# A change to a kernel

A Trainium2 kernel in raw Bass. Each change is traced through the code before it is run; then its result is given, and at the end why.

## The inputs

From the reference program:

~~~python
D_MODEL = 1024
BATCH = 1
SEQ = 512
DEPTH = 1
CHUNK = 64
Q_BLOCK = 128
SB_HEADS = 8
SB_HEAD_DIM = 64
SB_WIDTH = SB_HEADS * SB_HEAD_DIM
RET_HEADS = 4
RET_KEY_DIM = 128
RET_VALUE_DIM = 128
RET_QK_WIDTH = RET_HEADS * RET_KEY_DIM
RET_V_WIDTH = RET_HEADS * RET_VALUE_DIM
D_FF = 4 * D_MODEL
RMS_EPS = 1e-6
GN_EPS = 1e-5
ROPE_BASE = 10000.0
SPLIT_SIZES = (SB_WIDTH, SB_WIDTH, SB_WIDTH,
               RET_QK_WIDTH, RET_QK_WIDTH, RET_V_WIDTH, RET_V_WIDTH,
               D_MODEL, D_MODEL)
SPLIT_POINTS = tuple(int(p) for p in np.cumsum(SPLIT_SIZES)[:-1])
W_IN_COLS = int(sum(SPLIT_SIZES))
kernel_name = "sandwich_macaron_stickbreak_retention_hybrid"
_drawn_inputs = setup_inputs
def setup_inputs(seed: int = 0) -> dict:
    key = jax.random.key(seed)
    ks = jax.random.split(key, 20)
    def dense(k, fan_in, fan_out):
        return jax.random.normal(k, (DEPTH, fan_in, fan_out), jnp.float32) * fan_in ** -0.5
    def gain(k):
        return 1.0 + 0.02 * jax.random.normal(k, (DEPTH, D_MODEL), jnp.float32)
    return {
        "x": jax.random.normal(ks[0], (BATCH, SEQ, D_MODEL), jnp.float32),
        "g_ffn1_pre": gain(ks[1]),
        "g_ffn1_post": gain(ks[2]),
        "w_ffn1_gate": dense(ks[3], D_MODEL, D_FF),
        "w_ffn1_up": dense(ks[4], D_MODEL, D_FF),
        "w_ffn1_down": dense(ks[5], D_FF, D_MODEL),
        "g_mix_pre": gain(ks[6]),
        "w_in": dense(ks[7], D_MODEL, W_IN_COLS),
        "w_proj_sb": dense(ks[8], SB_WIDTH, D_MODEL),
        "w_proj_ret": dense(ks[9], RET_V_WIDTH, D_MODEL),
        "w_out": dense(ks[10], D_MODEL, D_MODEL),
        "g_mix_post": gain(ks[11]),
        "g_ffn2_pre": gain(ks[12]),
        "g_ffn2_post": gain(ks[13]),
        "w_ffn2_gate": dense(ks[14], D_MODEL, D_FF),
        "w_ffn2_up": dense(ks[15], D_MODEL, D_FF),
        "w_ffn2_down": dense(ks[16], D_FF, D_MODEL),
    }
def setup_inputs(seed=0):
    import zlib
    import numpy as np
    out = dict(_drawn_inputs(seed))
    spreads = {}
    factors = {'g_ffn1_pre': 2.904,
     'g_ffn1_post': 4.391,
     'g_mix_post': 11.022,
     'g_ffn2_pre': 19.849,
     'g_ffn2_post': 33.831}
    for name, (base, spread) in spreads.items():
        noise = np.random.default_rng([zlib.crc32(name.encode()), seed]).standard_normal(out[name].shape)
        drawn = base * np.exp(spread * noise) if base else spread * noise
        out[name] = __import__('jax').numpy.asarray(drawn.astype(out[name].dtype))
    for name, factor in factors.items():
        out[name] = (out[name] * factor).astype(out[name].dtype)
    return out
~~~

## The kernel

This version passes the check below. Parts that the changes do not touch are left out, as marked.

~~~python
from contextlib import ExitStack
import numpy as np
import concourse.bass as bass
from concourse import mybir
ALU = mybir.AluOpType
ACT = mybir.ActivationFunctionType
F32 = mybir.dt.float32
F32R = mybir.dt.float32r
P = 128
T = 512
D = 1024
KD = D // P
TT = T // P
FF = 4096
NF = FF // P
SBH, SBD = 8, 64
RH, RD = 4, 128
PAIRS = SBH * SBD // P
RMS_EPS, GN_EPS = 1e-6, 1e-5
ARENA = 212832
UNIT = KD * P
SLOTS = 4
AHEAD = 2
HALF = T // 2
KH = KD // 2
PRODUCTS = 7
NG = NF // 2
PE_ORDER = (1, 2, 6, 7, 5, 4, 3)
SPLIT_ORDER = (1, 2, 7, 6, 5, 4, 3)
DOWN_ORDER = (1, 7, 6, 4, 5, 2, 3)
DOWN_UNITS = 8
CHUNKS = 4
LEFT = 3
PLACE = {7: 0, 5: 1, 4: 2, 3: 3, 1: 4, 2: 5, 6: 6}
RAW11, RAW21, RAW12, RAW22 = range(4)
FIRST_SPLITS = ((RAW11, 0, UNIT), (RAW21, 0, UNIT // 2), (RAW21, UNIT // 2, UNIT // 2), (RAW12, 0, UNIT // 2),
                (RAW12, UNIT // 2, UNIT // 2), (RAW22, 0, UNIT // 2), (RAW22, UNIT // 2, UNIT // 2))
FIRST_FREE = {1: 5, 2: 5, 6: 6}
def made(p, m):
    return p * PRODUCTS + PE_ORDER.index(m) + 1
def splits(p, m):
    return p * PRODUCTS + SPLIT_ORDER.index(m) + 1
U_UP1 = 0
U_DOWN1 = U_UP1 + PRODUCTS * NG
U_V = U_DOWN1 + PRODUCTS * DOWN_UNITS
U_HEADS = U_V + 8
U_MERGE = U_HEADS + 5 * PAIRS
U_OUT = U_MERGE + 4 * KD
U_UP2 = U_OUT + KD
U_DOWN2 = U_UP2 + PRODUCTS * NG
U_END = U_DOWN2 + PRODUCTS * DOWN_UNITS
def raw_turn(u):
    return (u // SLOTS - (PRODUCTS - SLOTS) * NG // SLOTS * ((u >= U_DOWN1) + (u >= U_DOWN2))
            - 9 * ((u >= U_V) + (u >= U_END)))
C_QSB, C_KSB, C_VSB, C_QR, C_KR, C_VR, C_GR, C_GATE_SB, C_GATE_RET = 0, 4, 8, 12, 16, 20, 24, 28, 36
IDENT, EPS, MEAN, NEG_TRI, NEG_ONES = 0, 128, 130, 258, 386
# ... lines 57 to 62 stand in the diff
    c[:, IDENT:IDENT + P] = np.eye(P)
    c[:, MEAN:MEAN + P] = 1.0 / RD
    c[:, NEG_TRI:NEG_TRI + P] = np.where(p[:, None] >= p[None, :], -1.0, 0.0)
    c[:, NEG_ONES:NEG_ONES + P] = -1.0
    c[:, EPS] = RMS_EPS
    c[:, EPS + 1] = GN_EPS
    log_gamma = np.log(1.0 - 2.0 ** (-5.0 - np.arange(RH)))
    lag = np.arange(T)[None, :] - p[:, None]
    decay = np.where(lag[:, None] >= 0, np.exp(np.maximum(lag, 0)[:, None] * log_gamma[None, :, None]), 0.0)
    decay = (decay * RD ** -0.5).astype(np.float32)
    half = RD // 2
    inv = (np.float32(10000.0) ** (-np.arange(half, dtype=np.float32) / np.float32(half))).astype(np.float32)
    ang = (np.arange(T, dtype=np.float32)[None, :] * inv[:, None]).astype(np.float32)
    cos, sin = np.cos(ang.astype(np.float64)), np.sin(ang.astype(np.float64))
    rope = np.stack([np.concatenate([cos, cos]), np.concatenate([sin, -sin])], 1).astype(np.float32)
    return c, decay, rope
FILLS = [("q", 0), ("k", 0)]
for _p in range(PAIRS):
    FILLS += [("qr", _p), ("kr", _p)] + ([("q", _p + 1), ("k", _p + 1)] if _p + 1 < PAIRS else []) + [("g", _p)]
FILL_COL = {"q": C_QSB, "k": C_KSB, "qr": C_QR, "kr": C_KR, "g": C_GR}
SHARE = (15, 13, 11, 9, 6)
def schedule_heads():
    steps = []
    for p in range(PAIRS):
        steps += [[(p, 0, b), (p, 1, b)] for b in reversed(range(TT))]
        steps += [[(p, 2, b), (p, 2, b - 1)] for b in range(TT - 1, 0, -2)]
    fill = [("mm", f, k) for f in range(len(FILLS)) for k in range(KD)]
    fill += [("gate", j, k) for j in range(2) for k in range(KD)]
    per_pair = 12
    gn_at = {3: "a", 5: "d", 7: "e", 8: "g", 9: "f"}
    groups = []
    for n in range(per_pair * PAIRS + 12):
        step, half = n // 2, n % 2
        group = []
        if half == 0:
            if 1 <= step <= len(steps) and steps[step - 1][0][1] < 2:
                group += [("s", tile) for tile in steps[step - 1]]
            if step < len(steps):
                group += [("z", tile) for tile in steps[step]]
            if 2 <= step < len(steps) + 2:
                group += [("o", tile) for tile in steps[step - 2]]
        elif step < len(steps) and steps[step][0][1] < 2:
            group += [("split", tile) for tile in steps[step]]
        p, r = n // per_pair, n % per_pair
        if r == 11 and p < PAIRS:
            group.append(("sb_out", p))
        if p >= 1 and r in gn_at:
            group.append(("gn_" + gn_at[r], p - 1))
        groups.append(group)
    share = [SHARE[b] for b in reversed(range(TT))] + [SHARE[TT]] * (len(steps) // PAIRS - TT)
    dealt = [0]
    for n in range(len(groups)):
        dealt.append(dealt[-1] + share[n // 2 % len(share)])
    lead, last = 2 * KD + 4, per_pair * PAIRS - 6
    need = (len(FILLS) - 1) * KD
    events, at = fill[:lead], lead
    for n, group in enumerate(groups):
        events += group
        if n < last:
            upto = lead + (need - lead) * dealt[n + 1] // dealt[last]
        elif n < last + 2:
            upto = need + KD // 2 * (n + 1 - last)
        else:
            upto = need + KD + (len(fill) - need - KD) * (n - 1 - last) // (len(groups) - last - 2)
        events += fill[at:upto]
        at = upto
    return events
def chain_first(events):
    ordered, held = [], []
    split_ahead = False
    for ev in events:
        if ev[0] == "z" and ev[1][1] < 2:
            split_ahead = True
        if split_ahead and ev[0] in ("mm", "gate"):
            held.append(ev)
            continue
        ordered.append(ev)
        if ev[0] == "split" and ev[1][1] == 1:
            ordered += held
            held, split_ahead = [], False
    return ordered
def build(nc, x, gains, w_gate1, w_up1, w_down1, w_in, w_proj_sb, w_proj_ret, w_out,
          w_gate2, w_up2, w_down2, const, decay_t, rope_t, x_mid, out):
    with ExitStack() as ctx:
        base = -(-nc.sbuf_base // 32) * 32
        ctx.enter_context(nc.sbuf_tensor("arena", [P, ARENA // 4], F32))
        top = [0]
        def place(name, shape, dt=F32, at=None):
            size = -(-int(np.prod(shape[1:])) * 4 // 32) * 32
            off = top[0] if at is None else at
            if at is None:
                top[0] += size
            assert off + size <= ARENA, (name, off + size)
            return nc.alloc_sbuf_tensor_at(name, shape, dt, offset=base + off), off + size
        small_at = ARENA - 5 * 32 - 8 * P - CONST_BYTES
        cst, e = place("cst", [P, CONST_COLS], at=small_at)
        ssq, e = place("ssq", [P, 2 * TT], at=e)
        std, e = place("std", [P, 2 * TT], at=e)
        rstd, e = place("rstd", [P, 2 * TT], at=e)
        v_sum, e = place("v_sum", [P, TT, RH], at=e)
        tri, e = place("tri", [P, 2 * P], F32R, at=e)
        x_tok, _ = place("x_tok", [P, TT, D])
# ... lines 165 to 170 stand in the diff
            if i == SLOTS:
                mix_at = top[0]
            w_hi.append(place(f"w_hi{i}", [P, UNIT], F32R)[0])
# ... lines 174 to 195 stand in the diff
        a1, e1 = place("a1", [P, KD, HALF], at=e)
        m7_c, _ = place("m7_c", [P, T], at=e)
# ... lines 198 to 204 stand in the diff
                ((4, ea + 3 * UNIT * 4), (5, 2 * UNIT * 4), (6, 3 * UNIT * 4), (7, ea + 4 * UNIT * 4))]
        l_hi, l_lo, e = [], [], mix_at
        for i in range(LEFT):
            l_hi.append(place(f"l_hi{i}", [P, CHUNKS, HALF], F32R, at=e)[0])
            l_lo.append(place(f"l_lo{i}", [P, CHUNKS, HALF], F32R, at=e + UNIT * 4)[0])
            e += 2 * UNIT * 4
        assert e <= act_at
        d_m1, e = place("d_m1", [P, 2, T], at=ea)
        d_m7, e = place("d_m7", [P, 2, T], at=e)
        d_u2, e = place("d_u2", [P, 2, T], at=e)
        xn_m, e = place("xn_m", [P, 2, D], at=e)
        assert e <= small_at
        g_m, e = place("g_m", [P, 2, D], at=act_at + 2 * NG * HALF * 4)
        junk_m, e = place("junk_m", [P, D], at=e)
        quarter = NG * HALF * 4
        g_f, e = place("g_f", [P, 2, D], at=act_at + 4096)
        b22_hi, e = place("b22_hi", [P, UNIT], F32R, at=e)
        a21_hi, e = place("a21_hi", [P, KH, HALF], F32R, at=act_at + quarter + 4096)
        b22_lo, e = place("b22_lo", [P, UNIT], F32R, at=act_at + quarter + 12288)
        a21_lo, e = place("a21_lo", [P, KH, HALF], F32R, at=act_at + 2 * quarter + 4096)
        xn_f, e = place("xn_f", [P, 2, D], at=act_at + 3 * quarter + 4096)
        junk_f, e = place("junk_f", [P, D], at=e)
        assert e <= ea
# ... lines 228 to 234 stand in the diff
        gn_c, e2 = place("gn_c", [P, T], at=e2)
        cum_hi, e2 = place("cum_hi", [P, 2, 2, T - P], F32R, at=e2)
        assert e2 <= TT * D * 4
        sp, e3 = place("sp", [P, 2, T], at=region)
        wt, e3 = place("wt", [P, 4, T], at=e3)
        gn_t, e3 = place("gn_t", [P, T], at=e3)
        cum_lo, e3 = place("cum_lo", [P, 2, 2, T - P], F32R, at=e3)
        cum, e3 = place("cum", [P, 2, T - P], at=e3)
        assert e3 <= en
        v_sb, e3 = place("v_sb", [P, TT, T], at=en)
        v_r, e3 = place("v_r", [P, TT, T], at=e3)
        qk_hi, e3 = place("qk_hi", [P, 2, 2, T], F32R, at=e3)
        qk_lo, e3 = place("qk_lo", [P, 2, 2, T], F32R, at=e3)
# ... lines 248 to 254 stand in the diff
        o_r_hi, e4 = place("o_r_hi", [P, RH, T], F32R, at=e4)
        gn_l, _ = place("gn_l", [P, RH, T], at=e4)
        o_r_lo, e4 = place("o_r_lo", [P, RH, T], F32R, at=e4)
        sig, e6 = place("sig", [P, 4, T], at=region)
        tm, e6 = place("tm", [P, 2, 2, T], at=e6)
        assert e6 <= en
        m_hi, e5 = place("m_hi", [P, KD, T], F32R, at=en)
        m_lo, e5 = place("m_lo", [P, KD, T], F32R, at=e5)
        assert e5 <= oe, (e5, oe)
        ps = ctx.enter_context(nc.psum_tensor("ps", [P, 8, T], F32))
        def sem(name):
            return ctx.enter_context(nc.semaphore(name))
        raw_full = [sem(f"raw_full{i}") for i in range(SLOTS)]
        w_hi_done, w_lo_done, unit_done = sem("w_hi_done"), sem("w_lo_done"), sem("unit_done")
        ident_in, const_in, tables_in = sem("ident_in"), sem("const_in"), sem("tables_in")
        x_in = [sem(f"x_in{t}") for t in range(TT)]
        g_in = [sem(f"g_in{i}") for i in range(6)]
        y_ready, y_squared, y_std, y_rstd, y_scaled, x_done = (
            sem("y_ready"), sem("y_squared"), sem("y_std"), sem("y_rstd"), sem("y_scaled"), sem("x_done"))
        x_squared, x_std, x_rstd, xn_done, xt_done, h_hi_done, h_lo_done = (
            sem("x_squared"), sem("x_std"), sem("x_rstd"), sem("xn_done"), sem("xt_done"), sem("h_hi_done"),
            sem("h_lo_done"))
        silu_done, a_done = sem("silu_done"), sem("a_done")
        f_sum, l_hi_done, l_lo_done = sem("f_sum"), sem("l_hi_done"), sem("l_lo_done")
        r_load = [sem(f"r_load{q}") for q in range(DOWN_UNITS)]
        r_full = [sem(f"r_full{q}") for q in range(DOWN_UNITS)]
        y_squared_first, y_first = sem("y_squared_first"), sem("y_first")
        m1_in = [sem(f"m1_in{i}") for i in range(SLOTS)]
        t1_made = sem("t1_made")
        r_neg, d_copied, d_summed, y_half, m1_added = (
            sem("r_neg"), sem("d_copied"), sem("d_summed"), sem("y_half"), sem("m1_added"))
        xn_first, xt_first, hi_first, lo_first, w_head_hi, w_head_lo = (
            sem("xn_first"), sem("xt_first"), sem("hi_first"), sem("lo_first"), sem("w_head_hi"), sem("w_head_lo"))
        a1_kept, comb_done, s_hi_done, s_lo_done = sem("a1_kept"), sem("comb_done"), sem("s_hi_done"), sem("s_lo_done")
        t_done, copied, summed = sem("t_done"), sem("copied"), sem("summed")
        x_left = [sem("x_left0"), sem("x_left1")]
        v_ready, v_copied = sem("v_ready"), sem("v_copied")
        q_hi_done, q_lo_done, rope_mul, rope_done, g_copied = (
            sem("q_hi_done"), sem("q_lo_done"), sem("rope_mul"), sem("rope_done"), sem("g_copied"))
        z_ready, l_step, sp_raw, sp_ready, cum_done, s_done = (
            sem("z_ready"), sem("l_step"), sem("sp_raw"), sem("sp_ready"), sem("cum_done"), sem("s_done"))
        w_raw_done, w_masked, w_ret, o_done = sem("w_raw_done"), sem("w_masked"), sem("w_ret"), sem("o_done")
        osb_hi_done, osb_lo_done = sem("osb_hi_done"), sem("osb_lo_done")
        v_summed, v_centred = sem("v_summed"), sem("v_centred")
        x_spilled, x_early, x_back, tri_done = sem("x_spilled"), sem("x_early"), sem("x_back"), sem("tri_done")
        sp_hi_done, sp_lo_done, cum_hi_done, cum_lo_done = (
            sem("sp_hi_done"), sem("sp_lo_done"), sem("cum_hi_done"), sem("cum_lo_done"))
        gn_copied, gn_squared, gn_var, gn_std = (
            sem("gn_copied"), sem("gn_squared"), sem("gn_var"), sem("gn_std"))
        gate_abs, gate_exp, gate_ln, gate_log, gate_scaled, gate_made = (
            sem("gate_abs"), sem("gate_exp"), sem("gate_ln"), sem("gate_log"), sem("gate_scaled"), sem("gate_made"))
        gn_v, or_hi_done, or_lo_done = sem("gn_v"), sem("or_hi_done"), sem("or_lo_done")
        sig_done, tm_done, m_done, m_hi_done, m_lo_done = (
            sem("sig_done"), sem("tm_done"), sem("m_done"), sem("m_hi_done"), sem("m_lo_done"))
        out_stored = sem("out_stored")
        def wait(eng, s, value):
            if isinstance(value, int) and value <= 0:
                return
            eng.wait_ge(s, value)
        def cum_count(i):
            return 6 * (i // 8) + min(i % 8 + 1, 6) if i >= 0 else 0
        def c(col, n=P):
            return cst[:, col:col + n]
        events = schedule_heads()
        score_tiles = [e[1] for e in events if e[0] == "z"]
        sb_tiles = [t for t in score_tiles if t[1] < 2]
        ret_tiles = [t for t in score_tiles if t[1] == 2]
        o_tiles = [e[1] for e in events if e[0] == "o"]
        s_tiles = [e[1] for e in events if e[0] == "s"]
        assert o_tiles == score_tiles and s_tiles == sb_tiles
        O_SB, O_RET, FILL = 4, 5, 6
        GATE_BANK = (6, 7)
        G_PRE1, G_POST1, G_PRE_MIX, G_POST_MIX, G_PRE2, G_POST2 = range(6)
        G_TILE = (g_f[:, 0, :], g_m[:, 0, :], g_m[:, 1, :], g_f[:, 0, :], g_f[:, 1, :], g_m[:, 0, :])
        XN, JUNK = (xn_f, xn_m, xn_f), (junk_f, junk_m, junk_f)
        B_UP, B_M2, B_DOWN = (0, 1), 2, 3
        B_GATE, B_FIRST_UP = ((4, 1), (0, 1)), (2, 3)
        LAST = SLOTS
        def merge_bank(par, j):
            return ((6, 7, 0, 1), (2, 3, 4, 5))[par][j]
        def v_slot(j):
            return j + 1 if j in (4, 5) else j % SLOTS
        def half_units(stage_unit):
            return UNIT // 2 if stage_unit % 4 >= 2 else UNIT
        def unit_cols(u):
            return half_units(u - U_MERGE) if U_MERGE <= u < U_OUT else UNIT
# ... lines 341 to 348 left out
        def channels_of(half):
            return slice(half * KH, (half + 1) * KH)
# ... lines 351 to 374 left out
        def _(sp_eng):
            def load(u, slot, src, cols=UNIT):
# ... lines 377 to 385 left out
            def ffn_loads(fi, u0, wg, wu, wd, x_src):
                ud = u0 + PRODUCTS * NG
                def block(slot, p):
                    w = wg if slot in (RAW11, RAW21) else wu
                    d0 = 0 if slot in (RAW11, RAW12) else KH
                    return w.rearrange("(k p) c -> p k c", p=P)[:, d0:d0 + KH, bass.ts(p, 2 * P)]
# ... lines 392 to 417 left out
                def sum_load(m, q):
                    dst = d_sum[:, q, :].rearrange("p (g c) -> p g c", g=2)
# ... lines 420 to 446 left out
                sp_eng.wait_ge(t1_made, DOWN_UNITS * (fi + 1))
# ... lines 448 to 455 left out
                t1_used = ud + DOWN_ORDER.index(5) * DOWN_UNITS
                for q in range(SLOTS):
                    fetch(q, down_block((1, 0), q), (w_lo_done, t1_used + q + 1))
                sp_eng.wait_ge(w_lo_done, t1_used + DOWN_UNITS - 1)
                for t in (2, 3):
                    sp_eng.dma_start(x_tok[:, t, :], x_src[tok(t), :]).then_inc(x_back, 16)
                u = ud + DOWN_ORDER.index(2) * DOWN_UNITS
                for q in range(SLOTS, 2 * DOWN_UNITS):
                    fetch(q % SLOTS, down_block((1, q // DOWN_UNITS), q % DOWN_UNITS), (w_lo_done, u + q - SLOTS + 1))
# ... lines 465 to 486 left out
            with sp_eng.Fori(0, KD) as d:
                load(d * 4 + U_MERGE, 0, cols(w_in, d + C_GATE_SB))
                load(d * 4 + U_MERGE + 1, 1, cols(w_in, d + C_GATE_RET))
                load(d * 4 + U_MERGE + 2, 2, cols(w_proj_sb, d), UNIT // 2)
                load(d * 4 + U_MERGE + 3, 3, cols(w_proj_ret, d), UNIT // 2)
            sp_eng.wait_ge(x_spilled, 16 * TT)
            sp_eng.wait_ge(s_done, len(sb_tiles))
            sp_eng.wait_ge(gn_v, 2 * PAIRS)
# ... lines 495 to 512 left out
        def _(pe):
# ... lines 514 to 543 left out
            def transposed(n, t):
                pe.wait_ge(xn_done, TT * n + t + 1)
                for k in range(KD):
                    mm = pe.transpose(ps[:, tile_bank(n, t, k // KH), tok(k % KH)], XN[n][:, t % 2, k * P:(k + 1) * P],
                                      c(IDENT))
                mm.then_inc(xt_done, 1)
            def turn_identity(count):
                for _ in range(count):
                    pe.transpose(ps[:, 5, 0:P], c(IDENT), c(IDENT))
            def transposed_half(t, half):
                pe.wait_ge(xn_done if half else xn_first, t + 1)
                for k in range(KH):
                    mm = pe.transpose(ps[:, 2 * t + half, tok(k)], XN[0][:, t, (half * KH + k) * P:(half * KH + k + 1) * P],
                                      c(IDENT))
                mm.then_inc(xt_done if half else xt_first, 1)
            def first_gate_head():
                pe.wait_ge(lo_first, 2)
                wh, wl = FIRST_AT[RAW11]
                for part in range(2):
# ... lines 563 to 566 left out
                    for f in range(2):
                        o = ps[:, B_GATE[0][0], f * HALF:(f + 1) * HALF]
# ... lines 569 to 576 left out
            def blocks(bank, weights, hi, lo, first, last):
                for f in range(2):
                    o = ps[:, bank, f * HALF:(f + 1) * HALF]
                    for k in range(KH):
# ... lines 581 to 585 left out
                        mm = pe.matmul(o, wl, hi[:, k, :], start=False, stop=last and k == KH - 1,
                                       skip_group_check=True)
                return mm
            A11, A12 = (a1_hi[:, 0:KH], a1_lo[:, 0:KH]), (a1_hi[:, KH:KD], a1_lo[:, KH:KD])
            A21, A22 = (a21_hi, a21_lo), (a22_hi, a22_lo)
            def product_of(m, bank):
                stream = {1: A11, 2: A12, 3: (s4_hi, s4_lo), 4: A22, 5: (s1_hi, s1_lo), 6: (s2_hi, s2_lo),
# ... lines 593 to 663 left out
            def down_unit(fi, ud, u, tiles=(0, 1), last=False):
                ph, q = divmod(u, DOWN_UNITS)
# ... lines 666 to 677 left out
            def down(fi, u0, between):
                ud = u0 + PRODUCTS * NG
                for n in range(PRODUCTS * CHUNKS):
# ... lines 681 to 694 left out
                    if n < PRODUCTS * CHUNKS - 1:
                        for u in (2 * n, 2 * n + 1):
                            pe.wait_ge(w_lo_done, ud + u + 1)
                            down_unit(fi, ud, u, last=m in (3, 4) and u % DOWN_UNITS == DOWN_UNITS - 1
# ... lines 699 to 861 left out
            pe.wait_ge(osb_lo_done, PAIRS)
            def merge(d, par, waits, first=0):
                for j, (hi, lo, nk) in enumerate(((h_hi, h_lo, KD), (h_hi, h_lo, KD),
                                                  (o_sb_hi, o_sb_lo, PAIRS), (o_r_hi, o_r_lo, RH))):
# ... lines 866 to 925 left out
        def _(act_eng):
            act_eng.dma_start(cst[:, 0:MEAN], const[:, 0:MEAN]).then_inc(ident_in, 16)
            act_eng.preload_act_table_set("sqrt_and_others")
            def split(u, slot, turn, cols=UNIT):
# ... lines 930 to 972 left out
            def stream_hi(n, t):
                act_eng.wait_ge(xt_done, TT * n + t + 1)
                if n == 1 or t < 2:
                    o = h_hi if n == 1 else a1_hi
                    act_eng.activation(o[:, :, tok(t)], bank_pair(t).rearrange("p b (k c) -> p (b k) c", c=P), ACT.Copy
                                       ).then_inc(h_hi_done, 1)
                else:
# ... lines 980 to 983 left out
                    act_eng.activation(a22_hi[:, :, tok(t - 2)], block_of(n, t, 1), ACT.Copy).then_inc(h_hi_done, 1)
            def stream_hi_half(t, half):
                act_eng.wait_ge(xt_done if half else xt_first, t + 1)
                act_eng.activation(a1_hi[:, channels_of(half), tok(t)], block_of(0, t, half), ACT.Copy
                                   ).then_inc(h_hi_done if half else hi_first, 1)
            def head_hi():
                act_eng.wait_ge(raw_full[RAW11], 16)
                act_eng.activation(FIRST_AT[RAW11][0][:, 0:UNIT // 2], w_raw[:, RAW11, 0:UNIT // 2], ACT.Copy
# ... lines 992 to 996 left out
            def comb_hi(fi, m):
                hi, whole = {6: (s2_hi, s2), 7: (s3_hi, s3), 5: (s1_hi, s1), 3: (s4_hi, s4)}[m]
# ... lines 999 to 1017 left out
            def first_hi(fi, u0, i):
                raw, c0, cols = FIRST_SPLITS[i]
                if fi == 0 and i == 0:
                    c0, cols = UNIT // 2, UNIT // 2
# ... lines 1022 to 1051 left out
            def ffn(fi, u0, between):
# ... lines 1053 to 1102 left out
                for n in range(1, PRODUCTS * CHUNKS):
# ... lines 1104 to 1112 left out
                    if n == 5:
                        act_eng.wait_ge(unit_done, ud + DOWN_UNITS)
                        act_eng.activation(d_m1[:, :, :], bank_two(4), ACT.Copy).then_inc(d_copied, 1)
                    if n == 9:
                        act_eng.wait_ge(unit_done, ud + 2 * DOWN_UNITS)
# ... lines 1118 to 1128 left out
            def unit_hi(fi, ud, u):
                ph, q = divmod(u, DOWN_UNITS)
# ... lines 1131 to 1139 left out
                else:
                    if m == 5:
                        act_eng.wait_ge(t1_made, DOWN_UNITS * fi + q + 1)
                        src = t1_at(q)
                    else:
                        act_eng.wait_ge(r_full[q], 48 * fi + 16 * ph)
                        src = d_sum[:, q, :]
                act_eng.activation(w_hi[u % SLOTS][:, :], src, ACT.Copy).then_inc(w_hi_done, 1)
            def negate(ud, q):
                act_eng.wait_ge(w_lo_done, ud + DOWN_ORDER.index(7) * DOWN_UNITS + q + 1)
                act_eng.activation(d_sum[:, q, :], d_sum[:, q, :], ACT.Copy, scale=-1.0).then_inc(r_neg, 1)
# ... lines 1151 to 1166 left out
            def first_channels(n):
                act_eng.wait_ge(unit_done, (U_V if n == 0 else U_END) - DOWN_UNITS)
# ... lines 1169 to 1355 left out
        def _(dve):
            def split(u, slot, cols=UNIT):
# ... lines 1358 to 1404 left out
            def stream_lo_half(t, half):
                dve.wait_ge(h_hi_done if half else hi_first, t + 1)
                cs = channels_of(half)
                dve.tensor_tensor(a1_lo[:, cs, tok(t)], block_of(0, t, half), a1_hi[:, cs, tok(t)].bitcast(F32),
                                  ALU.subtract).then_inc(h_lo_done if half else lo_first, 1)
            def head_lo():
                cs = slice(0, UNIT // 2)
# ... lines 1412 to 1414 left out
            def stream_lo(n, t):
                dve.wait_ge(h_hi_done, TT * n + t + 1)
                if n == 1 or t < 2:
                    hi, lo = (h_hi, h_lo) if n == 1 else (a1_hi, a1_lo)
                    dve.tensor_tensor(lo[:, :, tok(t)], bank_pair(t).rearrange("p b (k c) -> p (b k) c", c=P),
                                      hi[:, :, tok(t)].bitcast(F32), ALU.subtract).then_inc(h_lo_done, 1)
                else:
                    dve.tensor_tensor(a21_lo[:, :, tok(t - 2)], block_of(n, t, 0), a21_hi[:, :, tok(t - 2)].bitcast(F32),
                                      ALU.subtract)
                    dve.tensor_tensor(a22_lo[:, :, tok(t - 2)], block_of(n, t, 1), a22_hi[:, :, tok(t - 2)].bitcast(F32),
# ... lines 1425 to 1427 left out
            def stream_sums(n, t):
                made_before = 4 * n + 4 * (t - 2)
                dve.wait_ge(a1_kept, n + t - 1)
                dve.tensor_tensor(half(s3, t), a1[:, 0:KH, tok(t - 2)], block_of(n, t, 0), ALU.subtract).then_inc(comb_done, 1)
                dve.wait_ge(comb_done, made_before + 1)
                dve.tensor_tensor(half(s2, t), block_of(n, t, 1), half(s3, t), ALU.subtract).then_inc(comb_done, 1)
# ... lines 1434 to 1436 left out
                dve.tensor_tensor(half(s4, t), a1[:, KH:KD, tok(t - 2)], half(s2, t), ALU.subtract).then_inc(comb_done, 1)
                dve.tensor_tensor(half(s1, t), half(s2, t), a1[:, 0:KH, tok(t - 2)], ALU.add).then_inc(comb_done, 1)
            def comb_lo(fi, m):
                dve.wait_ge(s_hi_done, 4 * fi + (6, 7, 5, 3).index(m) + 1)
                hi, lo, whole = {6: (s2_hi, s2_lo, s2), 7: (s3_hi, s3_lo, s3), 5: (s1_hi, s1_lo, s1),
                                 3: (s4_hi, s4_lo, s4)}[m]
# ... lines 1443 to 1457 left out
            def first_lo(u0, i):
                raw, c0, cols = FIRST_SPLITS[i]
                if u0 == U_UP1 and i == 0:
                    c0, cols = UNIT // 2, UNIT // 2
# ... lines 1462 to 1518 left out
            def ffn(fi, u0, between):
# ... lines 1520 to 1579 left out
                for n in range(PRODUCTS * CHUNKS):
# ... lines 1581 to 1592 left out
                    if n == 13:
                        dve.wait_ge(unit_done, ud + 3 * DOWN_UNITS)
                        dve.tensor_tensor(d_u2[:, :, :], d_m1[:, :, :], bank_two(5), ALU.add).then_inc(d_summed, 1)
                    if n == 17:
                        dve.wait_ge(unit_done, ud + 4 * DOWN_UNITS)
                        dve.wait_ge(d_summed, 4 * fi + 2)
                        dve.tensor_tensor(bank_two(0), d_u2[:, :, :], bank_two(0), ALU.add).then_inc(d_summed, 1)
                    if n == 21:
                        dve.wait_ge(unit_done, ud + 5 * DOWN_UNITS)
# ... lines 1602 to 1613 left out
            def unit_lo(ud, u):
                ph, q = divmod(u, DOWN_UNITS)
                src = d_sum[:, q, :]
# ... lines 1617 to 1625 left out
            def sum_t1_down(fi, ud, q):
# ... lines 1627 to 1630 left out
                dve.tensor_tensor(t1_at(q), d_sum[:, q, :], b11_at(q), ALU.subtract).then_inc(t1_made, 1)
# ... lines 1632 to 1874 left out
        def _(pool):
            def weight_sums(fi, ud, wd):
                for step, (j, d) in enumerate(((1, 1), (0, 0), (1, 0))):
                    for q in range(DOWN_UNITS):
                        if step == 0:
                            pool.wait_ge(t1_made, DOWN_UNITS * fi + q + 1)
                        elif step == 1:
                            pool.wait_ge(r_neg, DOWN_UNITS * fi + q + 1)
                        else:
                            pool.wait_ge(w_lo_done, ud + DOWN_ORDER.index(6) * DOWN_UNITS + q + 1)
                        src = wd.rearrange("(g j p) c -> p g j c", j=2, p=P)[:, 2 * q:2 * q + 2, j, d * T:(d + 1) * T]
                        pool.dma_start(d_sum[:, q, :].rearrange("p (g c) -> p g c", g=2), src, accum_op=ALU.add
# ... lines 1887 to 1938 left out
~~~

## The check

Each version is built for the chip and then run in the instruction-level simulator with its race detector on. The run must end, and the outputs must be finite and agree with the reference within bounds. A version can fail by a data race, a semaphore race, a deadlock, NaN or inf, wrong values, a read of memory that it has not written, or a refusal by the build. The simulator fills memory that was never written with NaN and refuses most reads of bytes that still belong to an earlier tile.

## Change 1, to the kernel above

~~~diff
--- before.py
+++ after.py
@@ -57,6 +57,7 @@
 CONST_COLS = 514
 CONST_BYTES = 2080
 LINE = 2048
+GAP = 512
 def constants():
     p = np.arange(P)
     c = np.zeros((P, CONST_COLS), np.float32)
@@ -165,6 +166,8 @@
         h_at = top[0]
         h_hi, _ = place("h_hi", [P, KD, T], F32R)
         h_lo, _ = place("h_lo", [P, KD, T], F32R)
+        raw_at = top[0] + GAP
+        top[0] = raw_at
         w_raw, _ = place("w_raw", [P, SLOTS, UNIT])
         w_hi, w_lo, w_sum = [], [], []
         for i in range(PRODUCTS):
@@ -174,22 +177,23 @@
             w_sum.append(place(f"w_sum{i}", [P, UNIT], at=top[0])[0])
             w_lo.append(place(f"w_lo{i}", [P, UNIT], F32R)[0])
         act_at = top[0]
-        assert act_at % LINE == 0
+        assert act_at % GAP == 0
         act, ea = place("act", [P, 2, 2, NG, HALF], at=act_at)
-        a22_hi, e = place("a22_hi", [P, KH, HALF], F32R, at=0)
+        a22_hi, e = place("a22_hi", [P, KH, HALF], F32R, at=32)
         a22_lo, e = place("a22_lo", [P, KH, HALF], F32R, at=e)
-        s4_hi, e = place("s4_hi", [P, KH, HALF], F32R, at=e)
-        s4, _ = place("s4", [P, KH, HALF], at=e)
-        s4_lo, e = place("s4_lo", [P, KH, HALF], F32R, at=e)
-        assert e == h_at
-        a1_hi, e = place("a1_hi", [P, KD, HALF], F32R, at=h_at)
-        a1_lo, e = place("a1_lo", [P, KD, HALF], F32R, at=e)
-        s1_hi, e = place("s1_hi", [P, KH, HALF], F32R, at=e)
-        s1, _ = place("s1", [P, KH, HALF], at=e)
-        s1_lo, e = place("s1_lo", [P, KH, HALF], F32R, at=e)
-        s2_hi, e = place("s2_hi", [P, KH, HALF], F32R, at=e)
-        s2, _ = place("s2", [P, KH, HALF], at=e)
-        s2_lo, e = place("s2_lo", [P, KH, HALF], F32R, at=e)
+        s4_hi, e = place("s4_hi", [P, KH, HALF], F32R, at=e + 32)
+        s4, _ = place("s4", [P, KH, HALF], at=e + 32)
+        s4_lo, e = place("s4_lo", [P, KH, HALF], F32R, at=e + 32)
+        assert e <= h_at + 128
+        a1_hi, e = place("a1_hi", [P, KD, HALF], F32R, at=h_at + 128)
+        a1_lo, e = place("a1_lo", [P, KD, HALF], F32R, at=e + 32)
+        s1_hi, e = place("s1_hi", [P, KH, HALF], F32R, at=e + 32)
+        s1, _ = place("s1", [P, KH, HALF], at=e + 32)
+        s1_lo, e = place("s1_lo", [P, KH, HALF], F32R, at=e + 32)
+        s2_hi, e = place("s2_hi", [P, KH, HALF], F32R, at=e + 32)
+        s2, _ = place("s2", [P, KH, HALF], at=e + 32)
+        s2_lo, e = place("s2_lo", [P, KH, HALF], F32R, at=e + 32)
+        assert e <= raw_at
         s3_hi, e = place("s3_hi", [P, KH, HALF], F32R, at=ea)
         s3, _ = place("s3", [P, KH, HALF], at=e)
         s3_lo, e = place("s3_lo", [P, KH, HALF], F32R, at=e)
@@ -198,7 +202,7 @@
         m1_c, e = place("m1_c", [P, T], at=e1)
         u2_c, e = place("u2_c", [P, T], at=e)
         assert e <= small_at
-        d_sum, e = place("d_sum", [P, DOWN_UNITS, UNIT], at=h_at)
+        d_sum, e = place("d_sum", [P, DOWN_UNITS, UNIT], at=h_at + 128)
         d_m1_raw = [place(f"d_m1_raw{i}", [P, UNIT], at=at)[0] for i, at in
                     enumerate((ea + 3 * UNIT * 4, ea, ea + UNIT * 4, 0))]
         d_t1 = [place(f"d_t1_{q}", [P, UNIT], at=at)[0] for q, at in
@@ -228,7 +232,7 @@
         decay, e = place("decay", [P, RH, T], at=mix_at)
         rope, e = place("rope", [P, 2, T], at=e)
         region = e
-        assert region % LINE == 0
+        assert region % GAP == 0
         en = region + 6 * D * 4
         sp_hi, e2 = place("sp_hi", [P, 2, T], F32R, at=0)
         sp_lo, e2 = place("sp_lo", [P, 2, T], F32R, at=e2)
@@ -248,7 +252,7 @@
         qk_r, e3 = place("qk_r", [P, 2, T], at=e3)
         g_r, e3 = place("g_r", [P, T], at=e3)
         proj_t, e3 = place("proj_t", [P, T], at=e3)
-        oe = (small_at - 4 * PAIRS * T * 4) // LINE * LINE
+        oe = (small_at - 4 * PAIRS * T * 4) // GAP * GAP
         assert e3 <= oe, (e3, oe)
         o_sb_hi, e4 = place("o_sb_hi", [P, PAIRS, T], F32R, at=oe)
         o_sb_lo, e4 = place("o_sb_lo", [P, PAIRS, T], F32R, at=e4)
~~~

### Trace

1. Hunks in order.
 - `GAP = 512` is added beside `LINE`.
 - `raw_at = top[0] + GAP` moves `w_raw`, all `w_hi`/`w_lo`, `mix_at` and `act_at`. The assert on `act_at` becomes a test modulo 512.
 - `a22_*` and `s4_*` move up from byte 0. `a1_*`, `s1_*` and `s2_*` move up to start at `h_at + 128`, with 32-byte gaps. The closing asserts become `e <= h_at + 128` and `e <= raw_at`.
 - `d_sum` moves to `h_at + 128`.
 - The `region` assert tests `GAP`.
 - `oe` is rounded down to `GAP`.
 - No semaphore, PSUM bank, shape or instruction changes.

2. Low addresses. `x_tok` takes 4·1024·4 = 16384 bytes, so `h_at` = 16384. `h_hi` and `h_lo` take 16384 each, to 49152. `raw_at` = 49664. `w_raw` takes 16384, to 66048. Seven pairs of 8192 end at `act_at` = 123392 = 241·512, so the assert holds. `mix_at` is 66048 + 4·8192 = 98816.

3. High addresses against `small_at`.
 - `small_at` is 212832 − 160 − 1024 − 2080 = 209568.
 - `act` takes 65536, so `ea` = 188928.
 - `s3` hi and lo give 197120, `a1` 205312, `m1_c` 207360, `u2_c` 209408. That is within 209568 by 160 bytes.
 - `d_m1`, `d_m7`, `d_u2` and `xn_m` add 20480 to `ea`, again 209408.
 - `d_t1_7` runs from `ea + 16384` for 4096, again 209408.
 - `junk_f` ends at `act_at` + 49152 + 4096 + 8192 + 4096 = `ea`, so `assert e <= ea` holds.

4. Mixer addresses. `l_hi`/`l_lo` end at 98816 + 24576 = 123392 = `act_at`, which is allowed. `decay` 8192 and `rope` 4096 give `region` = 111104 = 217·512. `en` = 135680. From `region`, `sp` 4096 + `wt` 8192 + `gn_t` 2048 + `cum_lo` 6144 + `cum` 3072 = 23552, under 24576. From `en`, the two `v`, two `qk`, `qk_r`, `g_r` and `proj_t` total 40960, so `e3` = 176640. `oe` is (209568 − 32768 = 176800) // 512 · 512 = 176640. `assert e3 <= oe` holds with equality. The four output tensors end at 209408, and `m_lo` ends at 168448. No build refusal comes from space.

5. Everything from `w_raw` up to the last tile below `small_at` shifts by the same 512 bytes, `oe` included (176128 before). Overlaps among those tiles are therefore unchanged. New overlaps can arise only below `raw_at`.

6. New low map.
 - `a22_hi` 32..4128, `a22_lo` 4128..8224.
 - `s4_hi` 8256..12352, `s4`/`s4_lo` 12384..16480.
 - `a1_hi` 16512..24704, `a1_lo` 24736..32928.
 - `s1_hi` 32960..37056, `s1_lo` 37088..41184.
 - `s2_hi` 41216..45312, `s2_lo` 45344..49440.
 - `d_sum` 16512..49280.
 Both asserts hold (16480 ≤ 16512, 49440 ≤ 49664). `s4` and `s4_lo` still share an address because both use the same `e + 32`; likewise `s1` and `s2`. All starts are multiples of 32, legal for 4-byte dtypes by the Trainium skill's SBUF page.

7. Does the tail of `a22_hi` hit `x_tok[:, 1]` while it is live? Bytes 4096..4128 are k = 3, columns 248..255, written at t = 3. That write follows `xt_done` ≥ TT·n + 4, and the transpose behind it waits `xn_done` for t = 3. The normalised tile 1 came earlier in that count, so the normalising read is done. In the second FFN tile 1 is also stored to DRAM; the waits on `x_left` are in lines left out.

8. The tail of `a22_lo`, 8192..8224, lies in `x_tok[:, 2]` and is also written at t = 3, by DVE. Normalisation of tile 2 precedes by the same count. The store of tile 2 in the second FFN is ordered by lines not printed; this place stays unsettled.

9. The tail of `s4_hi` lies in `x_tok[:, 3]`, whose bytes `s4` already overwrote before. `comb_hi` splits `s4` only after `s4` is made, so it adds no earlier access. The tail of `s4_lo`, 16384..16480, meets only `h_hi`, since `a1_hi` and `d_sum` begin at 16512. `h_hi` is written for n = 1, after the first up phase that read `s4_lo`, and its mixer readers precede the second FFN's streams.

10. Does `d_t1_5` (8192..12288) strike `a22_lo`? It also covers most of `s4_hi`, whose product 3 is last in `PE_ORDER`. Any wait that protects `s4_hi` follows product 4, the reader of `a22`, since the Trainium skill states matmuls complete in program order. `d_t1_6` overlaps both `s4` tiles, read by the same last product. `d_m1_raw[3]` at 0..4096 meets `a22_hi` alone, as before.

11. Reload of `x_tok` t = 2, 3 waits `w_lo_done, t1_used + DOWN_UNITS - 1`, so units 0..6 of T1 are split and `d_t1_5` and `d_t1_6` have been read. The new `a22_lo` and `s4_hi` bytes there died in the up phase.

12. `d_sum` against the moving operands. Unit 6 is 41088..45184 and now includes 96 bytes of `s1_lo`. Unit 7 (45184..49280) takes 128 bytes of `s2_hi`. Unit 5 takes 64 bytes of `s1_hi`, unit 4 takes 32 bytes of `a1_lo`.
 In the last pair, products run 1, 2, 6, 7, 5, 4, 3, so `s1` dies after `s2`. If unit 6 is loaded after product 6 only, its DMA would race product 5's read of `s1_lo`. If `sp_eng` loads units in index order, the wait for units 4 and 5 comes first on the same sequencer and covers unit 6. The callers of `sum_load` are left out, so neither reading is proved. Units 4, 5 and 7 gain only operands that die no later than those they already replaced.

13. `h_hi` and `h_lo` over `d_sum` at n = 1: `h_hi` (16384..32768) meets units 0..3, as before. `h_lo` (32768..49152) gains 128 bytes of unit 3, split before units 4..7 that it already had to follow. `d_sum` ends at 49280, below `w_raw` at 49664.

14. Weighing. All asserts hold, two with equality, and every alias inside the shifted block is preserved. The riskiest new access is the load of `d_sum` unit 6 over the last 96 bytes of `s1_lo`, then the `a22_lo` tail over `x_tok[:, 2]`. A race at either depends on waits not printed. No printed line shows a fault, and placing `d_sum` together with `a1_hi` keeps the units aligned to within 128 bytes. The forecast is a pass, with a data race as the alternative.

Verdict before the run: it passes the check (chance of passing: 63 in 100).

### Result

The version failed with a data race.

~~~text
RaceCondition: Single-core race (core 0)
WRITE(a22_lo_82) without proper synchronization with prior op READ(x_tok_55) that updates x_left1 to 16, but this WRITE only waited on x_left1 >= 0. The prior op is SDMA packets on HWDGE queue of SP (qSPDynamicHW) engines 0,1,2,3,4,5,6,7,8,9,10,11,12,13,14,15 (#193 on engine 0).
Prior Instruction I-415 :  SP DMACopy wait:S[x_done]>=7 out=[dt.float32@x_mid_set+262144:[[1024, 128], [1, 1024]]] in=[dt.float32@x_tok_55_set+2048:[[4096, 128], [1, 1024]]] queue=qSPDynamicHW mode=Copy oob_is_err=True cce_op=AluOpType.bypass single_packet=False ant_dge_precooked=True  update:S[x_left1]+=16
Current Instruction I-9155 : DVE TensorTensor out=[dt.float32r@a22_lo_82_set+128:[[1024, 128], [256, 4], [1, 128]]] in=[dt.float32@ps_set+3584:[[4096, 128], [1, 512]], dt.float32@a22_hi_81_set+128:[[1024, 128], [256, 4], [1, 128]]] op=AluOpType.subtract  update:S[h_lo_done]++1
~~~

## Trying a fix

Step 8 left this place unsettled. I-9155 is DVE's t = 3 write of `a22_lo`, bytes 8192..8224; I-415 still reads that tile 2 into `x_mid`. DVE waited only `x_left1 >= 0`, I-415 brings 16. Starting `a22_hi` at 0 returns both `a22` tensors to tiles 0 and 1.

~~~diff
--- before.py
+++ after.py
@@ -180,5 +180,5 @@
         assert act_at % GAP == 0
         act, ea = place("act", [P, 2, 2, NG, HALF], at=act_at)
-        a22_hi, e = place("a22_hi", [P, KH, HALF], F32R, at=32)
+        a22_hi, e = place("a22_hi", [P, KH, HALF], F32R, at=0)
         a22_lo, e = place("a22_lo", [P, KH, HALF], F32R, at=e)
         s4_hi, e = place("s4_hi", [P, KH, HALF], F32R, at=e + 32)
~~~

A pass is likely. `a22_lo` ends at 8192, so its write no longer meets tile 2; `a22_hi` leaves tile 1 too. `s4_hi` becomes 8224..12320 and `s4` 12352..16448, inside the assert's 16512. The tail of `s4_hi` in tile 3 follows `s4`, already written there. The remaining risk is the `d_sum` unit 6 load over `s1_lo`; the same aliases exist in the first FFN, while the reported race lies in the second. Chance of passing: 86 in 100.

The patched version passed the check.

The run confirms the cause: with `a22` back on 0 to 8192 the check passes, though the patched version was not run on a chip. This cures the fault without added order. It gives up the 32-byte shift of `a22` and 32 of the 64 bytes by which `s4_hi` moved (32 of 96 for `s4` and `s4_lo`); `GAP`, `raw_at` and the other moves stay. The waits that order the `s4` writes after the stores of tiles 2 and 3, and the `d_sum` unit 6 load after product 5, stand in lines left out, so for these the patch rests on the run. Whether the tail of `a22_hi` in tile 1 would have raced alone was not tested; the same line removes that overlap.

## Why change 1 failed

The deciding rule, from the simulator's race detector: an engine's write over bytes that an earlier DMA reads must be ordered after that DMA's completion, which its completion semaphore signals. Before the change the layout protected these lines, since `a22_lo` ended where tile 2 begins.

A chip is exposed too (not run): the Trainium skill's DMA page gives that semaphore as the ordering available. If the write wins, eight columns of tile 2 in `x_mid` carry `a22_lo` data.

The trace in hindsight. Step 8 reached the exact place, settled the normalising read and left the store "unsettled"; step 14 still forecast a pass and ranked this place second. The clause in step 8 that the store "is ordered by lines not printed" is false: the message shows that the write had waited for no count of `x_left1`.

The printed code pointed further. In `stream_lo` the only wait printed before the `a22_lo` write is `dve.wait_ge(h_hi_done, TT * n + t + 1)`, which follows PE and ACT work and names no store. `x_left0` and `x_left1` are declared as a pair, of which the message shows the second counting the store of tile 2, and the old layout put `a22` on 0 to 8192 and `s4` on 8192 to 16384, cut exactly between tiles 1 and 2. A move across that cut called for a wait that the writer had not needed before.

Step 14 instead ranked `d_sum` unit 6 over the last 96 bytes of `s1_lo` first. The patched version keeps that overlap unchanged, and the check found no race there. The address sums recount correctly, but the count "two with equality" in step 14 is too low: `e <= act_at`, `e <= ea`, `e3 <= oe` and `e2 <= TT * D * 4` (16384 on both sides) all hold with equality. That slip has no part in the race.

To carry over. When a hand-placed buffer moves by even 32 bytes over a tile that a DMA may still be storing, list each tile it newly touches and require the engine that now writes there to be ordered after the completion of that tile's store, for example by the full count of its semaphore, not merely after its compute readers.
